# Overlapping the phase boundaries: output projections, down projections, the start of each mixer trip and the end of the query phase

A Trainium2 kernel in raw Bass, reviewed for correctness before it was run.

## The reference

~~~python
import math
import jax, jax.numpy as jnp
from jax import lax
import numpy as np
D_MODEL = 2048
BATCH = 1
SEQ = 256
DEPTH = 2
GDN_HEADS = 8
GDN_HD = 128
GDN_W = GDN_HEADS * GDN_HD
GDN_CONV = 4
GDN_CHUNK = 64
SC_WIDTH = D_MODEL // 2
SC_CONV = 3
NSA_HEADS = 16
NSA_KV = 4
NSA_HD = 128
NSA_Q = NSA_HEADS * NSA_HD
NSA_KVW = NSA_KV * NSA_HD
CMP_LEN = 32
CMP_STRIDE = 16
CMP_HID = 256
SEL_BLOCK = 64
SEL_N = 16
WIN = 512
ATT_QBLK = 128
SEL_QBLK = 32
FORCE_BONUS = 1000.0
ROPE_THETA = 10000.0
D_FF = 5632
FFN_CONV = 3
EPS = 1e-6
NEG = -1e30
AB_COLS = 4 * GDN_W + 2 * GDN_HEADS + 3 * SC_WIDTH
NSA_COLS = NSA_Q + 6 * NSA_KVW + 3 * NSA_HEADS
kernel_name = "hybrid_deltanet_shortconv_nsa_convffn"
def split_cols(t, widths):
    offs = np.cumsum(widths)[:-1].tolist()
    return jnp.split(t, offs, axis=-1)
def rmsnorm(x, w):
    xf = x.astype(jnp.float32)
    y = xf * lax.rsqrt(jnp.mean(xf * xf, axis=-1, keepdims=True) + EPS)
    return (y * w.astype(jnp.float32)).astype(x.dtype)
def l2norm(x):
    return x * lax.rsqrt(jnp.sum(x * x, axis=-1, keepdims=True) + EPS)
def causal_dwconv(x, w):
    K = w.shape[0]
    S = x.shape[1]
    xp = jnp.pad(x, ((0, 0), (K - 1, 0), (0, 0)))
    return sum(xp[:, k:k + S] * w[k] for k in range(K))
def rope_tables(S, dim):
    inv = 1.0 / (ROPE_THETA ** (jnp.arange(0, dim, 2, dtype=jnp.float32) / dim))
    ang = jnp.arange(S, dtype=jnp.float32)[:, None] * inv[None, :]
    return jnp.cos(ang), jnp.sin(ang)
def apply_rope(x, cos, sin):
    x1, x2 = jnp.split(x, 2, axis=-1)
    c = cos[None, :, None, :]
    s = sin[None, :, None, :]
    return jnp.concatenate([x1 * c - x2 * s, x2 * c + x1 * s], axis=-1)
def gated_delta_chunked(q, k, v, g, beta):
    B, H, S, D = q.shape
    C = GDN_CHUNK
    N = S // C
    q = q * (D ** -0.5)
    rs = lambda t: t.reshape((B, H, N, C) + t.shape[3:])
    q, k, v, beta = rs(q), rs(k), rs(v), rs(beta)
    g = jnp.cumsum(rs(g), axis=-1)
    kb = k * beta[..., None]
    vb = v * beta[..., None]
    tril = jnp.tril(jnp.ones((C, C), dtype=bool))
    stril = jnp.tril(jnp.ones((C, C), dtype=bool), -1)
    gdiff = g[..., :, None] - g[..., None, :]
    decay = jnp.where(tril, jnp.exp(jnp.where(tril, gdiff, 0.0)), 0.0)
    Lm = jnp.where(stril, jnp.einsum('bhnid,bhnjd->bhnij', kb, k) * decay, 0.0)
    eye = jnp.eye(C, dtype=jnp.float32)
    T = lax.linalg.triangular_solve(eye + Lm, jnp.broadcast_to(eye, Lm.shape),
                                    left_side=True, lower=True)
    u = T @ vb
    w = T @ (kb * jnp.exp(g)[..., None])
    qk = jnp.where(tril, jnp.einsum('bhnid,bhnjd->bhnij', q, k) * decay, 0.0)
    def step(state, xs):
        qc, kc, uc, wc, gc, ac = xs
        vnew = uc - wc @ state
        o = (qc * jnp.exp(gc)[..., None]) @ state + ac @ vnew
        glast = gc[..., -1]
        kdec = kc * jnp.exp(glast[..., None] - gc)[..., None]
        state = state * jnp.exp(glast)[..., None, None] + jnp.einsum('bhcd,bhce->bhde', kdec, vnew)
        return state, o
    xs = tuple(jnp.moveaxis(t, 2, 0) for t in (q, k, u, w, g, qk))
    s0 = jnp.zeros((B, H, D, D), jnp.float32)
    _, o = lax.scan(step, s0, xs)
    return jnp.moveaxis(o, 0, 2).reshape(B, H, S, D)
def delta_shortconv_mixer(xn, w_in, w_out, conv_qkv, a_log, dt_bias, o_norm, conv_sc):
    B, S, _ = xn.shape
    H, D = GDN_HEADS, GDN_HD
    f32 = jnp.float32
    q, k, v, z, a, b, hb, gb, gc = split_cols(xn @ w_in, [H * D] * 4 + [H] * 2 + [SC_WIDTH] * 3)
    qkv = jax.nn.silu(causal_dwconv(jnp.concatenate([q, k, v], axis=-1), conv_qkv)).astype(f32)
    q, k, v = [t.reshape(B, S, H, D).transpose(0, 2, 1, 3) for t in jnp.split(qkv, 3, axis=-1)]
    g = -jnp.exp(a_log.astype(f32)) * jax.nn.softplus(a.astype(f32) + dt_bias.astype(f32))
    beta = jax.nn.sigmoid(b.astype(f32))
    o = gated_delta_chunked(l2norm(q), l2norm(k), v, g.transpose(0, 2, 1), beta.transpose(0, 2, 1))
    o = rmsnorm(o.transpose(0, 2, 1, 3), o_norm) * jax.nn.silu(z.astype(f32).reshape(B, S, H, D))
    y_a = o.reshape(B, S, H * D).astype(xn.dtype)
    y_b = gb * causal_dwconv(gc * hb, conv_sc)
    return jnp.concatenate([y_a, y_b], axis=-1) @ w_out
def nsa_compress(t, pos, w1, w2):
    B, G, S, D = t.shape
    r = CMP_LEN // CMP_STRIDE
    nc = S // CMP_STRIDE - r + 1
    tr = t.reshape(B, G, S // CMP_STRIDE, CMP_STRIDE, D)
    blocks = jnp.concatenate([tr[:, :, j:j + nc] for j in range(r)], axis=3)
    blocks = (blocks + pos).reshape(B, G, nc, CMP_LEN * D)
    return jax.nn.gelu(blocks @ w1) @ w2
def nsa_compressed_branch(q, kc, vc):
    S = q.shape[3]
    nc = kc.shape[2]
    t = jnp.arange(S)
    valid = (jnp.arange(nc) * CMP_STRIDE + CMP_LEN - 1)[None, :] <= t[:, None]
    s = jnp.einsum('bgrsd,bgcd->bgrsc', q, kc)
    p = jnp.where(valid, jax.nn.softmax(jnp.where(valid, s, NEG), axis=-1), 0.0)
    return jnp.einsum('bgrsc,bgcd->bgrsd', p, vc), p
def nsa_selected_branch(q, k, v, p_cmp):
    B, G, R, S, D = q.shape
    nc = p_cmp.shape[-1]
    ns = S // SEL_BLOCK
    n_sel = min(SEL_N, ns)
    cs = jnp.arange(nc) * CMP_STRIDE
    ss = jnp.arange(ns) * SEL_BLOCK
    ov = jnp.minimum(cs[:, None] + CMP_LEN, ss[None, :] + SEL_BLOCK) - jnp.maximum(cs[:, None], ss[None, :])
    M = (jnp.clip(ov, 0, None) / CMP_STRIDE).astype(jnp.float32)
    score = jnp.einsum('bgrsc,cn->bgsn', p_cmp, M)
    t = jnp.arange(S)
    blk = jnp.arange(ns)
    cur = (t // SEL_BLOCK)[:, None]
    valid = blk[None, :] * SEL_BLOCK <= t[:, None]
    forced = (blk[None, :] == 0) | (blk[None, :] == cur) | (blk[None, :] == cur - 1)
    score = jnp.where(valid, score + jnp.where(forced, FORCE_BONUS, 0.0), NEG)
    _, idx = lax.top_k(score, n_sel)
    kb = k.reshape(B, G, ns, SEL_BLOCK, D)
    vb = v.reshape(B, G, ns, SEL_BLOCK, D)
    nq = S // SEL_QBLK
    q_ch = q.reshape(B, G, R, nq, SEL_QBLK, D).transpose(3, 0, 1, 2, 4, 5)
    i_ch = idx.reshape(B, G, nq, SEL_QBLK, n_sel).transpose(2, 0, 1, 3, 4)
    t_ch = t.reshape(nq, SEL_QBLK)
    bi = jnp.arange(B)[:, None, None, None]
    gi = jnp.arange(G)[None, :, None, None]
    def block(args):
        qb, ib, tb = args
        kg = kb[bi, gi, ib].reshape(B, G, SEL_QBLK, n_sel * SEL_BLOCK, D)
        vg = vb[bi, gi, ib].reshape(B, G, SEL_QBLK, n_sel * SEL_BLOCK, D)
        kpos = (ib[..., None] * SEL_BLOCK + jnp.arange(SEL_BLOCK)).reshape(B, G, SEL_QBLK, n_sel * SEL_BLOCK)
        mask = (kpos <= tb[None, None, :, None])[:, :, None]
        s = jnp.einsum('bgrqd,bgqkd->bgrqk', qb, kg)
        p = jax.nn.softmax(jnp.where(mask, s, NEG), axis=-1)
        return jnp.einsum('bgrqk,bgqkd->bgrqd', p, vg)
    o = lax.map(block, (q_ch, i_ch, t_ch))
    return o.transpose(1, 2, 3, 0, 4, 5).reshape(B, G, R, S, D)
def nsa_window_branch(q, k, v):
    B, G, R, S, D = q.shape
    QB = ATT_QBLK
    KL = WIN + QB
    nb = S // QB
    kp = jnp.pad(k, ((0, 0), (0, 0), (WIN, 0), (0, 0)))
    vp = jnp.pad(v, ((0, 0), (0, 0), (WIN, 0), (0, 0)))
    q_bl = q.reshape(B, G, R, nb, QB, D).transpose(3, 0, 1, 2, 4, 5)
    def block(args):
        qb, i = args
        start = i * QB
        kb = lax.dynamic_slice_in_dim(kp, start, KL, axis=2)
        vb = lax.dynamic_slice_in_dim(vp, start, KL, axis=2)
        tq = start + jnp.arange(QB)
        tk = start - WIN + jnp.arange(KL)
        mask = (tk[None, :] <= tq[:, None]) & (tk[None, :] > tq[:, None] - WIN) & (tk[None, :] >= 0)
        s = jnp.einsum('bgrqd,bgkd->bgrqk', qb, kb)
        p = jax.nn.softmax(jnp.where(mask, s, NEG), axis=-1)
        return jnp.einsum('bgrqk,bgkd->bgrqd', p, vb)
    o = lax.map(block, (q_bl, jnp.arange(nb)))
    return o.transpose(1, 2, 3, 0, 4, 5).reshape(B, G, R, S, D)
def nsa_mixer(xn, w_in, w_out, pos_k, w1_k, w2_k, pos_v, w1_v, w2_v, cos, sin):
    B, S, _ = xn.shape
    H, G, D = NSA_HEADS, NSA_KV, NSA_HD
    R = H // G
    f32 = jnp.float32
    q, kc, vc, ks, vs, kw, vw, gt = split_cols((xn @ w_in).astype(f32), [H * D] + [G * D] * 6 + [3 * H])
    q = apply_rope(q.reshape(B, S, H, D), cos, sin) * (D ** -0.5)
    q = q.reshape(B, S, G, R, D).transpose(0, 2, 3, 1, 4)
    rk = lambda t: apply_rope(t.reshape(B, S, G, D), cos, sin).transpose(0, 2, 1, 3)
    rv = lambda t: t.reshape(B, S, G, D).transpose(0, 2, 1, 3)
    kc, ks, kw = rk(kc), rk(ks), rk(kw)
    vc, vs, vw = rv(vc), rv(vs), rv(vw)
    gates = jax.nn.sigmoid(gt).reshape(B, S, 3, G, R).transpose(2, 0, 3, 4, 1)[..., None]
    kcmp = nsa_compress(kc, pos_k.astype(f32), w1_k.astype(f32), w2_k.astype(f32))
    vcmp = nsa_compress(vc, pos_v.astype(f32), w1_v.astype(f32), w2_v.astype(f32))
    o_cmp, p_cmp = nsa_compressed_branch(q, kcmp, vcmp)
    o_slc = nsa_selected_branch(q, ks, vs, p_cmp)
    o_win = nsa_window_branch(q, kw, vw)
    o = gates[0] * o_cmp + gates[1] * o_slc + gates[2] * o_win
    o = o.transpose(0, 3, 1, 2, 4).reshape(B, S, H * D).astype(xn.dtype)
    return o @ w_out
def conv_ffn(xn, w_gu, conv_w, w_down):
    gate, up = jnp.split(xn @ w_gu, 2, axis=-1)
    return (jax.nn.silu(causal_dwconv(gate, conv_w)) * up) @ w_down
def setup_inputs(seed: int = 0) -> dict:
    key = jax.random.key(seed)
    ks = iter(jax.random.split(key, 32))
    nrm = lambda shape, scale: jax.random.normal(next(ks), shape, jnp.float32) * scale
    NE = (DEPTH + 1) // 2
    NO = DEPTH // 2
    x = nrm((BATCH, SEQ, D_MODEL), 1.0)
    norm_w = 1.0 + nrm((DEPTH, 4, D_MODEL), 0.02)
    ab_w_in = nrm((NE, D_MODEL, AB_COLS), D_MODEL ** -0.5)
    ab_w_out = nrm((NE, GDN_W + SC_WIDTH, D_MODEL), (GDN_W + SC_WIDTH) ** -0.5)
    gdn_conv = nrm((NE, GDN_CONV, 3 * GDN_W), GDN_CONV ** -0.5)
    gdn_a_log = jnp.log(jax.random.uniform(next(ks), (NE, GDN_HEADS), jnp.float32, 1.0, 16.0))
    dt = jnp.exp(jax.random.uniform(next(ks), (NE, GDN_HEADS), jnp.float32, math.log(1e-3), math.log(1e-1)))
    gdn_dt_bias = dt + jnp.log(-jnp.expm1(-dt))
    gdn_norm = 1.0 + nrm((NE, GDN_HD), 0.02)
    sc_conv = nrm((NE, SC_CONV, SC_WIDTH), SC_CONV ** -0.5)
    nsa_w_in = nrm((NO, D_MODEL, NSA_COLS), D_MODEL ** -0.5)
    nsa_w_out = nrm((NO, NSA_Q, D_MODEL), NSA_Q ** -0.5)
    cmp_pos_k = nrm((NO, CMP_LEN, NSA_HD), 0.02)
    cmp_w1_k = nrm((NO, CMP_LEN * NSA_HD, CMP_HID), (CMP_LEN * NSA_HD) ** -0.5)
    cmp_w2_k = nrm((NO, CMP_HID, NSA_HD), CMP_HID ** -0.5)
    cmp_pos_v = nrm((NO, CMP_LEN, NSA_HD), 0.02)
    cmp_w1_v = nrm((NO, CMP_LEN * NSA_HD, CMP_HID), (CMP_LEN * NSA_HD) ** -0.5)
    cmp_w2_v = nrm((NO, CMP_HID, NSA_HD), CMP_HID ** -0.5)
    ffn_w_gu = nrm((DEPTH, D_MODEL, 2 * D_FF), D_MODEL ** -0.5)
    ffn_conv = nrm((DEPTH, FFN_CONV, D_FF), FFN_CONV ** -0.5)
    ffn_w_down = nrm((DEPTH, D_FF, D_MODEL), D_FF ** -0.5)
    return {"x": x, "norm_w": norm_w, "ab_w_in": ab_w_in, "ab_w_out": ab_w_out,
            "gdn_conv": gdn_conv, "gdn_a_log": gdn_a_log, "gdn_dt_bias": gdn_dt_bias,
            "gdn_norm": gdn_norm, "sc_conv": sc_conv, "nsa_w_in": nsa_w_in, "nsa_w_out": nsa_w_out,
            "cmp_pos_k": cmp_pos_k, "cmp_w1_k": cmp_w1_k, "cmp_w2_k": cmp_w2_k,
            "cmp_pos_v": cmp_pos_v, "cmp_w1_v": cmp_w1_v, "cmp_w2_v": cmp_w2_v,
            "ffn_w_gu": ffn_w_gu, "ffn_conv": ffn_conv, "ffn_w_down": ffn_w_down}
def reference(x, norm_w, ab_w_in, ab_w_out, gdn_conv, gdn_a_log, gdn_dt_bias, gdn_norm, sc_conv,
              nsa_w_in, nsa_w_out, cmp_pos_k, cmp_w1_k, cmp_w2_k, cmp_pos_v, cmp_w1_v, cmp_w2_v,
              ffn_w_gu, ffn_conv, ffn_w_down):
    cos, sin = rope_tables(x.shape[1], NSA_HD)
    h = x
    for l in range(DEPTH):
        i = l // 2
        xn = rmsnorm(h, norm_w[l, 0])
        if l % 2 == 0:
            m = delta_shortconv_mixer(xn, ab_w_in[i], ab_w_out[i], gdn_conv[i], gdn_a_log[i],
                                      gdn_dt_bias[i], gdn_norm[i], sc_conv[i])
        else:
            m = nsa_mixer(xn, nsa_w_in[i], nsa_w_out[i], cmp_pos_k[i], cmp_w1_k[i], cmp_w2_k[i],
                          cmp_pos_v[i], cmp_w1_v[i], cmp_w2_v[i], cos, sin)
        h = h + rmsnorm(m, norm_w[l, 1])
        f = conv_ffn(rmsnorm(h, norm_w[l, 2]), ffn_w_gu[l], ffn_conv[l], ffn_w_down[l])
        h = h + rmsnorm(f, norm_w[l, 3])
    return h
_drawn_inputs = setup_inputs
def setup_inputs(seed=0):
    import zlib
    import numpy as np
    out = dict(_drawn_inputs(seed))
    spreads = {}
    factors = {'gdn_norm': 16.08, 'cmp_pos_k': 27.674, 'cmp_pos_v': 4.489}
    for name, (base, spread) in spreads.items():
        noise = np.random.default_rng([zlib.crc32(name.encode()), seed]).standard_normal(out[name].shape)
        drawn = base * np.exp(spread * noise) if base else spread * noise
        out[name] = __import__('jax').numpy.asarray(drawn.astype(out[name].dtype))
    for name, factor in factors.items():
        out[name] = (out[name] * factor).astype(out[name].dtype)
    return out
~~~

## The kernel before

This version passed the check below.

Parts that the change does not touch are left out, as marked.

~~~python
from contextlib import ExitStack
import concourse.bass as bass
from concourse import mybir
F32 = mybir.dt.float32
F32R = mybir.dt.float32r
ACT = mybir.ActivationFunctionType
ALU = mybir.AluOpType
AX = mybir.AxisListType
P = 128
S = 256
D = 2048
KD = D // P
FF = 5632
KF = FF // P
DN_K = KF // 4
HEADS = 8
TT = S // P
LEVELS = 7
NG, NR = 4, 4
WINS = S // 16 - 1
CW = NG * WINS
EPS = 1e-6
NEG = -1e30
SCALE = float(P) ** -0.5
PHASES = ["ab", "qkv", "mix", "out0", "gu0", "dn0", "gate", "kv", "cmp", "q", "out1", "gu1", "dn1"]
N_UNITS = dict(ab=1, qkv=24, mix=32, out0=16, gu0=88, dn0=64, gate=1, kv=24, cmp=8, q=16, out1=16, gu1=88, dn1=64)
N_TILES = dict(N_UNITS, dn0=16, dn1=16, cmp=4)
# ... lines 28 to 33 left out
UNITS = _u
PARAM = {}
# ... lines 36 to 40 left out
N_PARAM = _c
# ... lines 42 to 79 left out
def build(nc, A, out):
# ... lines 81 to 84 left out
    KB = 1024
    with ctx:
        def sem(name):
            return ctx.enter_context(nc.semaphore(name))
# ... lines 89 to 91 left out
        XO = 64 * KB
# ... lines 93 to 95 left out
        MO = 96 * KB
# ... lines 97 to 100 left out
        WO = MO + 88 * KB
        qkv = at("qkv", MO + 32 * KB, [P, 3, 4, 2, S])
        G = MO + 56 * KB
        gb_ = at("gb_", G, [P, TT, P])
        gl = at("gl", G + KB, [P, 6, TT, HEADS])
        X = at("X", G, [P, 4, P])
        PT = at("PT", G + 2 * KB, [P, 4, P])
# ... lines 108 to 182 left out
        R = small("R", [P, S])
# ... lines 184 to 203 left out
        lin = [ctx.enter_context(nc.psum_tensor(f"lin{i}", [P, 512], F32)) for i in range(4)]
        aux = [ctx.enter_context(nc.psum_tensor(f"aux{i}", [P, 512], F32)) for i in range(4)]
# ... lines 206 to 322 left out
        def _(pe):
            def passes(u, bank, hi_, lo_, nk, start, stop, ready=None, slot=None):
# ... lines 325 to 337 left out
                for k in range(nk):
                    m = pe.matmul(bank[:, 0:S], lo[u.half][:, k, :], hi_(k), start=False, stop=stop and k == nk - 1,
                                  skip_group_check=True)
                m.then_inc(s_unit, 1)
                if slot is not None:
                    slot(nk)
            def x_unit(u, t, norm=None, slot=None, last=3):
                after(pe, s_free, t.n - last)
                def ready(k):
                    if norm is not None and k % 4 == 0:
                        sum_squares(norm, k // 4)
# ... lines 349 to 352 left out
                passes(u, lin[t.bank], lambda k: xhl[:, k, 0, :], lambda k: xhl[:, k, 1, :], KD, True, True,
                       ready=ready, slot=slot if norm is None else spread)
            def x_pair(units, tiles, norm):
                after(pe, s_free, tiles[1].n - 3)
                for u in units:
                    pe.wait_ge(s_lo, u.n + 1)
                def product(e, w, x, q, first=False, done=None, last=False):
                    for k in range(4 * q, 4 * q + 4):
                        m = pe.matmul(lin[tiles[e].bank][:, 0:S], (lo if w else hi)[units[e].half][:, k, :],
                                      xhl[:, k, x, :], start=first and k == 0, stop=last and k == KD - 1,
                                      skip_group_check=True)
                    if done is not None:
                        m.then_inc(done, 1)
                for q in range(3):
                    pe.wait_ge(s_xhi, 4 * norm + q + 1)
# ... lines 368 to 403 left out
            def turn_ab():
                pe.wait_ge(s_free, T0["ab"] + 1)
                for t in range(TT):
                    m = pe.transpose(aux[2][:, t * P:(t + 1) * P], abf[:, t * P:(t + 1) * P], ident)
# ... lines 408 to 424 left out
            def norms(n):
                pe.wait_ge(g["dq"], n + 1)
                for k in range(2):
                    m = pe.matmul(lin[2 + k][:, :], ones, dqk[:, 4 * k:4 * k + 4, :], start=True, stop=True)
                m.then_inc(g["qb"], 1)
            for j in range(4):
                plan = {(1, 15): turn_ab, (2, KD): lambda: column_sums(0, 0), (3, KD): lambda: column_sums(1, 1)}
# ... lines 432 to 440 left out
            for j in range(4):
                qkv_unit(j, 5, lambda k, j=j: first[j, k](0) if (j, k) in first else None)
            def mix(i):
                n = i + 1
                def turn():
                    pe.wait_ge(g["kn"], n)
                    pe.wait_ge(g["vw"], n)
                    for q in range(4):
# ... lines 449 to 452 left out
                def grams():
                    pe.wait_ge(g["kb"], n)
                    for bank, rhs in ((aux[0], kb), (aux[1], qn)):
                        for q in range(4):
# ... lines 457 to 523 left out
                    pe.wait_ge(g["do"], n)
                    pe.matmul(aux[0][:, :], ones, do_[:, :, :], start=True, stop=True).then_inc(g["ob"], 1)
                plan = {0: [turn], 1: [grams], 16: [first_v], 17: [state], 18: [second_v], 19: [outputs],
                        20: [out_norm], 21: [out_scale], 22: [lambda: spread(n)], 23: [lambda: norms(n)]}
                for l in range(LEVELS):
                    plan[2 + 2 * l] = [lambda l=l: inv_a(l)]
                    plan[3 + 2 * l] = [lambda l=l: inv_b(l)]
                for j in range(8):
                    x_unit(Unit("mix", j, i, 8), Tile("mix", j, i, 8, bank=(j + 1) % 2), last=1,
                           slot=lambda k, j=j: [f() for f in plan.get(3 * j + {7: 0, 15: 1, 16: 2}.get(k, 99), [])])
            with pe.Fori(0, 4) as i:
                mix(i)
            def out_phase(phase):
                def tiles(i):
                    for j in range(4):
                        t = Tile(phase, j, i)
                        after(pe, s_free, t.n - 3)
                        passes(Unit(phase, j, i), lin[t.bank], lambda k: yhl[:, k, 0, :],
                               lambda k: yhl[:, k, 1, :], KD, True, True)
                pe.wait_ge(s_ylo, 12 if phase == "out0" else 28)
                with pe.Fori(0, 4) as i:
                    tiles(i)
            def up_phase(phase, norm):
                x_pair([Unit(phase, j) for j in range(2)], [Tile(phase, j) for j in range(2)], norm)
                x_unit(Unit(phase, 2), Tile(phase, 2), slot=lambda k: factors(norm) if k == 7 else None)
                x_unit(Unit(phase, 3), Tile(phase, 3))
                with pe.Fori(1, 22) as i:
                    for j in range(4):
                        x_unit(Unit(phase, j, i), Tile(phase, j, i))
            def down_phase(phase, layer):
                pe.wait_ge(s_midlo, KF * (layer + 1))
                with pe.Fori(0, 8) as i:
                    for a in range(2):
                        t = Tile(phase, a, i, 2)
                        pe.wait_ge(s_free, t.n - 1)
                        for q in range(4):
                            passes(Unit(phase, 4 * a + q, i, 8), lin[t.bank],
                                   lambda k: mid[:, DN_K * q + k, 0, :], lambda k: mid[:, DN_K * q + k, 1, :],
                                   DN_K, q == 0, q == 3)
            def junction(j):
                pe.wait_ge(s_ssq, 17 * j)
                for t in range(TT):
                    m = pe.matmul(aux[1][:, t:t + 1], ssq[:, t * P:(t + 1) * P], ones[:, 0:1],
                                  start=True, stop=True, skip_group_check=True)
                m.then_inc(s_post, 1)
                pe.wait_ge(s_pbc2, j)
                pe.matmul(aux[1][:, 0:S], ones, diag[0], start=True, stop=True).then_inc(s_pbc, 1)
            out_phase("out0")
            junction(1)
            up_phase("gu0", 1)
            down_phase("dn0", 0)
            junction(2)
            x_pair([Unit("gate", 0), Unit("kv", 0)], [Tile("gate", 0), Tile("kv", 0)], 2)
            def kv(i):
                for j in range(8):
# ... lines 579 to 582 left out
                    if j == 2 and peeled:
                        pe.wait_ge(s_free, T0["gate"] + 1)
                        for t in range(TT):
                            m = pe.transpose(aux[1][:, t * P:(t + 1) * P], gts[:, t * P:(t + 1) * P], ident)
# ... lines 587 to 590 left out
            def turn_v(i, g_):
                pe.wait_ge(s_free, Tile("kv", 4 + g_, i, 8).n + 1)
                after(pe, ns["vk"], 4 * i + g_ - 1)
                for t in range(TT):
# ... lines 595 to 599 left out
            for kind in range(2):
# ... lines 601 to 603 left out
                for ht in range(2):
                    t = Tile("cmp", 2 * kind + ht)
                    pe.wait_ge(s_free, t.n - 3)
                    for q in range(2):
                        u = Unit("cmp", 4 * kind + 2 * ht + q)
                        pe.wait_ge(s_hi, u.n + 1)
                        for k in range(KD):
                            m = pe.matmul(lin[t.bank][:, 0:S], hi[u.half][:, k, :], window(16 * q + k),
                                          start=q == 0 and k == 0, stop=False, skip_group_check=True)
                        m.then_inc(s_wh, 1)
                        pe.wait_ge(s_lo, u.n + 1)
                        for k in range(KD):
                            m = pe.matmul(lin[t.bank][:, 0:S], lo[u.half][:, k, :], window(16 * q + k),
                                          start=False, stop=q == 1 and k == KD - 1, skip_group_check=True)
                        m.then_inc(s_unit, 1)
            def compressed():
                pe.wait_ge(ns["h1"], 2)
# ... lines 621 to 630 left out
            def scores(h, g_, r):
# ... lines 632 to 638 left out
                pe.matmul(aux[1][:, :], qs[:, r, P:S], kt[:, 1:3, g_, :], start=True, stop=True).then_inc(ns["sc"], 1)
            def turn_p(h):
                pe.wait_ge(ns["p"], h + 1)
                after(pe, ns["pta"], h)
# ... lines 643 to 651 left out
            def values(h, g_, r):
# ... lines 653 to 660 left out
                pe.matmul(o_[:, 0:S], vcs[0:WINS, :], ptc[0:WINS, :], start=False, stop=True,
                          skip_group_check=True).then_inc(ns["pv"], 1)
            def queries(i):
                for j in range(4):
                    def slot(k, j=j):
                        if k == 3 and (j > 1 or not isinstance(i, int)):
                            turn_p(4 * i + j - 2)
                        if k == 8 and (j > 0 or not isinstance(i, int)):
                            scores(4 * i + j - 1, i if j > 0 else i - 1, (j - 1) % 4)
                        if k == 13 and (j > 1 or not isinstance(i, int)):
                            values(4 * i + j - 2, i if j > 1 else i - 1, (j - 2) % 4)
                    t = Tile("q", j, i, bank=j % 2)
                    pe.wait_ge(s_free, t.n - 1)
                    passes(Unit("q", j, i), lin[t.bank], lambda k: xhl[:, k, 0, :], lambda k: xhl[:, k, 1, :],
                           KD, True, True, slot=slot)
                    if j == 0 and isinstance(i, int):
                        compressed()
            queries(0)
            with pe.Fori(1, 4) as i:
                queries(i)
            scores(15, 3, 3)
            turn_p(14)
            values(14, 3, 2)
            turn_p(15)
            values(15, 3, 3)
            out_phase("out1")
            junction(3)
            up_phase("gu1", 3)
            down_phase("dn1", 1)
            junction(4)
        @block.scalar
        def _(act):
            def split(u, nk=KD, lo_done=True):
                act.wait_ge(s_w[u.raw], u.loads)
                after(act, s_wh, u.n - 1)
                after(act, s_lo, u.n - 1)
                act.activation(hi[u.half][:, 0:nk, :], raw[u.raw][:, 0:nk, :], ACT.Copy).then_inc(s_hi, 1)
            def norm(nn, group, then):
                w = normw[:, 2 * nn, :]
                for q in range(4):
                    group(q)
# ... lines 702 to 713 left out
            split(Unit("ab", 0))
            norm(0, lambda q: act.wait_ge(s_x[q], 16), lambda: split(Unit("ab", 1)))
            factors(0)
            split(Unit("ab", 2))
            def qkv_tiles(i, squares=True, also=None):
                for j in range(4):
# ... lines 720 to 726 left out
                    tiles = qkv[:, :, :, :, :].rearrange("p a b c t -> p (a b c) t")
                    act.activation(tiles[:, c, :], cv[j % 2][:, :], ACT.Silu).then_inc(s_silu, 1)
                    if square:
                        act.activation(sqt[(j + 1) % 2][:, :], tiles[:, c - 1, :], ACT.Square).then_inc(g["sq"], 1)
                    if also is not None and j in also:
                        also[j]()
# ... lines 733 to 760 left out
            qkv_tiles(5, False, {1: lambda: take_spread(0)})
            def mix(i):
                n = i + 1
                act.activation(vw[:, :, :], qkv[:, 2, i, :, :], ACT.Copy).then_inc(g["vw"], 1)
                def exps():
                    act.wait_ge(g["dt"], n)
# ... lines 767 to 769 left out
                def zsilu():
                    act.wait_ge(s_free, Tile("mix", 1, i, 8).n + 1)
                    act.activation(zs[:, :, :], zs[:, :, :], ACT.Silu).then_inc(g["zs2"], 1)
                def yev(l):
# ... lines 774 to 816 left out
                    off = U0[phase] + j + per * i + 2
                    if off >= UNITS:
                        return
                    nk = DN_K if any(U0[x] <= off < U0[x] + N_UNITS[x] for x in ("dn0", "dn1")) else KD
                else:
                    nk = DN_K if phase[:2] == "dn" else KD
                split(Unit(phase, j + 2, i, per), nk)
            def take_out(t, u, m, j, b):
                act.wait_ge(s_unit, u.n + 1)
                act.wait_ge(s_ssq, 17 * (j - 1) + 1 + m)
                act.activation(sqd[b][:, :], lin[t.bank][:, 0:S], ACT.Square).then_inc(s_msq, 1)
                act.activation(mout[:, m, :], lin[t.bank][:, 0:S], ACT.Copy, scale=norm1[:, 2 * j - 1, m, :]).then_inc(s_free, 1)
            def out_phase(phase, jn):
                def tiles(i):
                    for j in range(4):
                        u, t = Unit(phase, j, i), Tile(phase, j, i)
                        take_out(t, u, 4 * i + j, jn, j % 2)
                        if not isinstance(i, int) or j < 3:
                            look(phase, j, i)
                with act.Fori(0, 3) as i:
                    tiles(i)
                tiles(3)
            def up_phase(phase, layer):
                def pairs(i):
                    for a in range(2):
                        c = 2 * i + a
                        if not isinstance(i, int) or 4 * i + 2 * a > 0:
                            look(phase, 2 * a, i)
                        act.wait_ge(s_conv, 24 + KF * layer + c + 1)
                        after(act, s_mid, KF * layer + c - 1)
                        act.activation(sil[a][:, :], cv[a][:, :], ACT.Silu).then_inc(s_silu, 1)
                        look(phase, 2 * a + 1, i)
                        act.wait_ge(s_mid, KF * layer + c + 1)
                        act.activation(mid[:, c, 0, :], mf[a][:, :], ACT.Copy).then_inc(s_midhi, 1)
                factors(2 * layer + 1)
                act.wait_ge(s_hstore, 16 * (2 * layer + 1))
                pairs(0)
                with act.Fori(1, 21) as i:
                    pairs(i)
                pairs(21)
            def down_phase(phase, jn):
                def tiles(i):
                    for a in range(2):
                        for q in range(4):
# ... lines 861 to 869 left out
            def junction(j, u=None):
                act.wait_ge(s_post, j)
                act.activation(tiny[:, 2:4], aux[1][:, 0:2], ACT.Sqrt, bias=eps, scale=1.0 / D).then_inc(s_root, 1)
                if j < 4:
                    split(Unit(u, 1))
                    norm(j, lambda q: act.wait_ge(s_hn, 4 * (j - 1) + q + 1), lambda: split(Unit(u, 2)))
            out_phase("out0", 1)
            junction(1, "gu0")
# ... lines 878 to 881 left out
            def swap(t, u, b):
                act.wait_ge(s_unit, u.n + 1)
                act.activation(up[b][0:64, :], lin[t.bank][64:128, 0:S], ACT.Copy)
                act.activation(up[b][64:128, :], lin[t.bank][0:64, 0:S], ACT.Copy).then_inc(ns["swap"], 1)
            def kv(i):
                for j in range(8):
# ... lines 888 to 909 left out
            for kind in range(2):
                for ht in range(2):
                    for q in range(2):
                        j = 4 * kind + 2 * ht + q
                        if q == 1:
                            t = Tile("cmp", 2 * kind + ht)
                            act.wait_ge(s_unit, U0["cmp"] + j + 1)
                            act.activation(half[ht][:, :], lin[t.bank][:, CW:2 * CW], ACT.Copy).then_inc(s_half, 1)
                        look("cmp", j)
                act.wait_ge(s_free, T0["cmp"] + 2 * kind + 2)
                act.activation(h1[:, 2 * kind:2 * kind + 2, :], h1[:, 2 * kind:2 * kind + 2, :],
                               ACT.Gelu_apprx_tanh).then_inc(ns["h1"], 1)
# ... lines 922 to 924 left out
            def exps(h):
# ... lines 926 to 933 left out
                m.then_inc(ns["ex"], 1)
            def take_p(h):
                act.wait_ge(ns["tp"], h + 1)
                act.activation(pt[:, :, 0:P], aux[2][:, 0:S].rearrange("p (b t) -> p b t", b=2), ACT.Copy)
# ... lines 938 to 940 left out
            def take_o(h, r):
                act.wait_ge(ns["pv"], h + 1)
                after(act, s_ylo, 12 + h - 1)
                act.activation(of[r % 2][:, :], lin[2 + r % 2][:, 0:S], ACT.Copy)
                act.activation(yhl[:, h, 0, :], lin[2 + r % 2][:, 0:S], ACT.Copy).then_inc(ns["oc"], 1)
            def group(g_):
                after(act, ns["pv"], 4 * g_)
# ... lines 948 to 953 left out
                    if j > 0 or not isinstance(i, int):
                        split(Unit("q", j + 1, i))
                        exps(4 * i + j - 1)
                    if j > 1 or not isinstance(i, int):
                        take_o(4 * i + j - 2, (j - 2) % 4)
                    if j == 1:
                        group(i)
                    query(j, i)
                    if j == 0 and isinstance(i, int):
                        act.wait_ge(ns["k2"], 1)
                        act.activation(kc_[:, :, :], aux[0][:, 0:CW], ACT.Copy)
                        act.activation(vc_[0:WINS, :, :], aux[1][0:WINS, :], ACT.Copy).then_inc(ns["kc"], 1)
            queries(0)
            with act.Fori(1, 4) as i:
                queries(i)
            exps(15)
            take_p(14)
            take_o(14, 2)
            split(Unit("q", 17))
            take_p(15)
            take_o(15, 3)
            out_phase("out1", 3)
            junction(3, "gu1")
            up_phase("gu1", 1)
            down_phase("dn1", 4)
            junction(4)
        @block.vector
        def _(dve):
            def split(u, nk=KD):
                dve.wait_ge(s_hi, u.n + 1)
                after(dve, s_unit, u.n - 1)
                dve.tensor_tensor(lo[u.half][:, 0:nk, :], raw[u.raw][:, 0:nk, :],
                                  hi[u.half][:, 0:nk, :].bitcast(F32), ALU.subtract).then_inc(s_lo, 1)
            def take(u, t, dst, factor):
                dve.wait_ge(s_unit, u.n + 1)
                dve.tensor_tensor(dst, lin[t.bank][:, 0:S], factor, ALU.mult).then_inc(s_free, 1)
                dve.wait_ge(s_free, t.n + 1)
            def step(ins):
                dve.wait_ge(v_.sem, v_.mark(ins))
            def norm_low(nn, q):
# ... lines 994 to 998 left out
                ins.then_inc(s_xlo, 1)
            def diagonal(cols, dst, roots, count, done):
                dve.wait_ge(roots, count)
                step(dve.reciprocal(cols, cols))
                for t in range(dst.shape[1]):
                    ins = dve.tensor_scalar(dst[:, t, :], ident, cols[:, t:t + 1], None, ALU.mult)
                ins.then_inc(done, 1)
            for b in range(2):
                dve.memset(cbuf[b][:, :], 0.0)
# ... lines 1008 to 1024 left out
                    if k < taps - 1:
                        step(ins)
                    elif last is not None:
                        ins.then_inc(last, 1)
                    else:
                        step(ins)
            def qkv_tiles(i, also=None):
                for j in range(4):
                    t = Tile("qkv", j, i, bank=(j + 1) % 2 if isinstance(i, int) and i == 5 else None)
                    c = i * 4 + j
                    if also is not None and j in also:
                        also[j]()
                    take(Unit("qkv", j, i), t, cbuf[j % 2][:, 3:3 + S], rstd[:, :])
                    after(dve, s_silu, c - 1)
                    conv(cv[j % 2][:, :], cbuf[j % 2], lambda k: gconv[:, c, k:k + 1], 4, s_conv)
                    split(Unit("qkv", j + 2, i))
            def gates_first():
                logits = aux[2][:, 0:S].rearrange("p (t c) -> p t c", t=TT)
                dve.wait_ge(g["ab"], 1)
                dve.tensor_tensor(gl[:, 0, :, :], logits[:, :, 0:8], dtb.unsqueeze(1).broadcast_to([P, TT, HEADS]),
                                  ALU.add).then_inc(g["hb"], 1)
            def gates_second():
                a0, a1, a2, a3, a4, a5 = [gl[:, k, :, :] for k in range(6)]
                dve.wait_ge(g["eg"], 1)
                step(dve.tensor_scalar(a3, a1, 1.0, None, ALU.add))
                dve.tensor_scalar(a5, a5, 1.0, None, ALU.add)
                step(dve.scalar_tensor_tensor(a4, a3, -1.0, a1, ALU.add, ALU.subtract))
                dve.reciprocal(bcol.rearrange("p t i a -> p t (i a)"), a5)
                step(dve.reciprocal(a3, a3))
                step(dve.tensor_tensor(a4, a4, a3, ALU.mult))
                step(dve.tensor_tensor(a2, a2, a4, ALU.subtract))
# ... lines 1056 to 1069 left out
                dve.wait_ge(g["kd"], 1)
                dve.tensor_tensor(bge, bge, bcol[:, 1, :, :], ALU.mult)
            dve.memset(gb_[:, :, :], 0.0)
            dve.memset(rc[:, 32:40], 0.0)
            qkv_tiles(0, {1: gates_first, 3: gates_second})
            with dve.Fori(1, 4) as i:
                v_.enter(i, 12, first=1)
                qkv_tiles(i)
                v_.leave(4)
            qkv_tiles(4, {1: gates_third, 3: norm_columns})
            qkv_tiles(5, {0: exp_beta})
            y4 = yhl[:, :, :, :].rearrange("p (i a) l t -> p i a l t", a=2)
            def mix(i):
                n = i + 1
                def qk_norm():
                    dve.wait_ge(g["bcc"], n)
                    for t in range(2):
                        for h in range(2):
                            dve.tensor_scalar(dt_[:, 2 * h + t, :], bc[:, 0, h, t * P:(t + 1) * P],
                                              gcol[:, t, i, h:h + 1], 0.0, ALU.subtract, ALU.min)
                    for h in range(2):
                        ins = dve.tensor_scalar(tiny[:, 48 + h:49 + h], bc[:, 0, h, P - 1:P],
                                                gcol[:, 0, i, h:h + 1], None, ALU.subtract)
                    ins.then_inc(g["dt"], 1)
                    dve.wait_ge(g["qb"], n)
                    dve.scalar_tensor_tensor(qn[:, :, :], qkv[:, 0, i, :, :], SCALE,
                                             lin[2][:, :].rearrange("p (h t) -> p h t", h=2), ALU.mult, ALU.mult)
                    dve.tensor_tensor(kn[:, :, :], qkv[:, 1, i, :, :], lin[3][:, :].rearrange("p (h t) -> p h t", h=2),
                                      ALU.mult).then_inc(g["kn"], 1)
                    dve.wait_ge(g["kn"], n)
                    dve.tensor_tensor(kb[:, :, :], kn[:, :, :], bc[:, 1, :, :], ALU.mult).then_inc(g["kb"], 1)
                    dve.wait_ge(g["eg"], n + 1)
                    dve.tensor_tensor(qg[:, :, :], qn[:, :, P:S], eg[:, :, :], ALU.mult).then_inc(g["qg"], 1)
                def vbs():
                    dve.wait_ge(g["tp"], n)
                    for h in range(2):
                        for t in range(2):
                            q = 2 * h + t
                            dve.tensor_scalar(vb[:, q, :], aux[3][:, q * P:(q + 1) * P], bcol[:, t, i, h:h + 1],
                                              None, ALU.mult)
                        dve.tensor_scalar(kdec[:, h, :], aux[2][:, 2 * h * P:(2 * h + 1) * P],
                                          tiny[:, 50 + h:51 + h], None, ALU.mult)
                        ins = dve.tensor_scalar(kbg[:, h, :], aux[2][:, (2 * h + 1) * P:(2 * h + 2) * P],
                                                bge[:, i, h:h + 1], None, ALU.mult)
                    ins.then_inc(g["vb"], 1)
                def masks():
                    dve.wait_ge(g["kk"], n)
# ... lines 1117 to 1131 left out
                def low(a):
                    dve.wait_ge(s_yhi, 3 * i + 2 * a + 1)
                    dve.tensor_tensor(y4[:, i + 4, a, 1, :], cv[a][:, :], y4[:, i + 4, a, 0, :].bitcast(F32),
                                      ALU.subtract).then_inc(s_ylo, 1)
                def out_scaled():
                    dve.wait_ge(g["ob"], n)
# ... lines 1138 to 1140 left out
                    dve.tensor_tensor(ot[:, :, :], ot[:, :, :], zs[:, :, :], ALU.mult).then_inc(s_yf, 1)
                def out_low():
                    dve.wait_ge(s_yhi, 3 * i + 2)
                    dve.tensor_tensor(y4[:, i, :, 1, :], ot[:, :, :], y4[:, i, :, 0, :].bitcast(F32),
                                      ALU.subtract).then_inc(s_ylo, 1)
                plan = {0: [qk_norm, vbs], 1: [masks], 17: [lambda: low(0)], 20: [out_diag], 23: [out_scaled]}
                for l in range(LEVELS):
                    plan.setdefault(3 + 2 * l, []).append(lambda l=l: inv(l))
                for j in range(8):
                    for s_ in range(3):
                        for f in plan.get(3 * j + s_, []):
                            f()
                    u, t = Unit("mix", j, i, 8), Tile("mix", j, i, 8, bank=(j + 1) % 2)
                    a, w = (j - 2) // 3, (j - 2) % 3
                    if j < 2:
                        take(u, t, zs[:, j, :], rstd[:, :])
                    elif w == 0:
                        take(u, t, up[0][:, :], sqd[0][:, :])
                    elif w == 1:
                        take(u, t, cbuf[a][:, 3:3 + S], up[0][:, :])
                        conv(cv[a][:, :], cbuf[a][:, 1:3 + S], lambda k: sconv[:, i, a, k:k + 1], 3, None)
                    else:
                        take(u, t, up[0][:, :], rstd[:, :])
                        dve.tensor_tensor(cv[a][:, :], cv[a][:, :], up[0][:, :], ALU.mult).then_inc(s_yf, 1)
                    split(Unit("mix", j + 2, i, 8))
                    if j == 7:
                        out_low()
                low(1)
            MIX_STEPS = 8
            with dve.Fori(0, 4) as i:
                v_.enter(i, MIX_STEPS)
                mix(i)
                v_.leave(4)
            def look(phase, j, i=0, per=4):
                if isinstance(i, int):
                    off = U0[phase] + j + per * i + 2
                    if off >= UNITS:
                        return
                    nk = DN_K if any(U0[x] <= off < U0[x] + N_UNITS[x] for x in ("dn0", "dn1")) else KD
                else:
                    nk = DN_K if phase[:2] == "dn" else KD
                split(Unit(phase, j + 2, i, per), nk)
            def add_square(m, j, b):
                dve.wait_ge(s_msq, 16 * (j - 1) + m + 1)
                dve.wait_ge(s_ssq, 17 * (j - 1) + 1 + m)
                dve.tensor_tensor(ssq[:, :], ssq[:, :], sqd[b][:, :], ALU.add).then_inc(s_ssq, 1)
            def out_phase(phase, jn):
                dve.memset(ssq[:, :], 0.0).then_inc(s_ssq, 1)
                def tiles(i):
                    for j in range(4):
                        add_square(4 * i + j, jn, j % 2)
# ... lines 1192 to 1195 left out
                tiles(3)
            def up_phase(phase, layer):
                def pairs(i):
                    for a in range(2):
                        c = 2 * i + a
                        take(Unit(phase, 2 * a, i), Tile(phase, 2 * a, i), cbuf[a][:, 3:3 + S], rstd[:, :])
                        dve.wait_ge(s_silu, 24 + KF * layer + c - 1)
                        conv(cv[a][:, :], cbuf[a][:, 1:3 + S], lambda k: fconv[:, layer, c, k:k + 1], 3, s_conv)
                        if not isinstance(i, int) or 4 * i + 2 * a > 0:
                            look(phase, 2 * a, i)
                        take(Unit(phase, 2 * a + 1, i), Tile(phase, 2 * a + 1, i), up[a][:, :], rstd[:, :])
                        dve.wait_ge(s_silu, 24 + KF * layer + c + 1)
                        after(dve, s_midhi, KF * layer + c - 1)
                        dve.tensor_tensor(mf[a][:, :], sil[a][:, :], up[a][:, :], ALU.mult).then_inc(s_mid, 1)
                        look(phase, 2 * a + 1, i)
                        dve.wait_ge(s_midhi, KF * layer + c + 1)
                        dve.tensor_tensor(mid[:, c, 1, :], mf[a][:, :], mid[:, c, 0, :].bitcast(F32),
                                          ALU.subtract).then_inc(s_midlo, 1)
                dve.wait_ge(s_rs, 2 * layer + 2)
                pairs(0)
                with dve.Fori(1, 21) as i:
# ... lines 1217 to 1220 left out
            def down_phase(phase, jn):
                dve.memset(ssq[:, :], 0.0).then_inc(s_ssq, 1)
                def tiles(i):
                    for a in range(2):
                        for q in range(4):
# ... lines 1226 to 1232 left out
            def junction(j, last, u=None):
# ... lines 1234 to 1237 left out
                dve.wait_ge(s_hload, 16 * j)
                dve.wait_ge(s_free, T0[last] + 16)
                def add(q):
                    m4 = mout[:, 4 * q:4 * q + 4, :]
# ... lines 1242 to 1308 left out
            for kind in range(2):
                for ht in range(2):
                    for q in range(2):
                        if q == 1:
                            t = Tile("cmp", 2 * kind + ht)
                            dve.wait_ge(s_half, 2 * kind + ht + 1)
                            dve.tensor_tensor(h1[:, 2 * kind + ht, :], lin[t.bank][:, 0:CW], half[ht][:, :],
                                              ALU.add).then_inc(s_free, 1)
                        look("cmp", 4 * kind + 2 * ht + q)
            def query(j, i):
# ... lines 1319 to 1344 left out
            def low(h, r):
                dve.wait_ge(ns["oc"], h + 1)
                dve.tensor_tensor(yhl[:, h, 1, :], of[r % 2][:, :], yhl[:, h, 0, :].bitcast(F32),
                                  ALU.subtract).then_inc(s_ylo, 1)
            def queries(i):
                for j in range(4):
                    if j > 0 or not isinstance(i, int):
                        maxima(4 * i + j - 1)
                        split(Unit("q", j + 1, i))
                        weigh(4 * i + j - 1)
                    if j > 1 or not isinstance(i, int):
                        low(4 * i + j - 2, (j - 2) % 4)
                    query(j, i)
            queries(0)
            with dve.Fori(1, 4) as i:
                v_.enter(i, 20, first=1)
                queries(i)
                v_.leave(4)
            maxima(15)
            weigh(15)
            split(Unit("q", 17))
            low(14, 2)
            low(15, 3)
            out_phase("out1", 3)
            junction(3, "out1", "gu1")
            up_phase("gu1", 1)
            down_phase("dn1", 4)
            junction(4, "dn1")
        @block.gpsimd
        def _(pool):
            pool.wait_ge(s_prm, 16)
            pool.wait_ge(s_l0c, 16)
            def select(n):
                pool.tensor_tensor(sel[:, :, :], ones.unsqueeze(1).broadcast_to([P, 4, P]),
                                   onehot[:, n, :].unsqueeze(2).broadcast_to([P, 4, P]), ALU.mult).then_inc(g["sel"], 1)
            def diagonals(n):
# ... lines 1381 to 1406 left out
def layouts(np, a):
    f = np.float32
    def chunks(v):
        v = v.reshape(v.shape[:-1] + (v.shape[-1] // P, P))
        return np.moveaxis(v, -1, 0)
# ... lines 1412 to 1490 left out
def kernel(**inputs):
# ... lines 1492 to 1496 left out
    A = {k[3:]: nc.dram_tensor(k, v.shape, F32, kind="ExternalInput").ap() for k, v in arrays.items()}
    A["residual"] = nc.dram_tensor("residual", (P, KD, S), F32, kind="Internal").ap()
    out = nc.dram_tensor("out", (P, KD, S), F32, kind="ExternalOutput").ap()
# ... lines 1500 to 1503 left out
~~~

## The change

The change removes stalls where one phase hands over to the next. The first output projection starts on the y chunks already finished, the down projection waits for `mid` a quarter at a time, and two output tiles of the second layer are interleaved with the last attention heads. On VectorE, `kn` is produced first in each mixer trip so that the transposes can start sooner, and some low-part splits move off the critical path. The products and their operands are unchanged; only their order and some PSUM banks differ.

~~~diff
--- before.py
+++ after.py
@@ -535,14 +535,20 @@
                 mix(i)
             def out_phase(phase):
                 def tiles(i):
                     for j in range(4):
-                        t = Tile(phase, j, i)
-                        after(pe, s_free, t.n - 3)
+                        peeled = isinstance(i, int)
+                        def ready(k):
+                            if peeled and j == 0 and k in (0, 6, 14, 15):
+                                pe.wait_ge(s_ylo, {0: 9, 6: 11, 14: 11, 15: 12}[k])
+                        if peeled and phase == "out1" and j < 2:
+                            continue
+                        t = Tile(phase, j, i, bank=j if phase == "out1" else None)
+                        after(pe, s_free, t.n - (1 if phase == "out0" and peeled and j == 0 else 3))
                         passes(Unit(phase, j, i), lin[t.bank], lambda k: yhl[:, k, 0, :],
-                               lambda k: yhl[:, k, 1, :], KD, True, True)
-                pe.wait_ge(s_ylo, 12 if phase == "out0" else 28)
-                with pe.Fori(0, 4) as i:
+                               lambda k: yhl[:, k, 1, :], KD, True, True, ready=ready if phase == "out0" else None)
+                tiles(0)
+                with pe.Fori(1, 4) as i:
                     tiles(i)
             def up_phase(phase, norm):
                 x_pair([Unit(phase, j) for j in range(2)], [Tile(phase, j) for j in range(2)], norm)
                 x_unit(Unit(phase, 2), Tile(phase, 2), slot=lambda k: factors(norm) if k == 7 else None)
@@ -550,14 +556,14 @@
                 with pe.Fori(1, 22) as i:
                     for j in range(4):
                         x_unit(Unit(phase, j, i), Tile(phase, j, i))
             def down_phase(phase, layer):
-                pe.wait_ge(s_midlo, KF * (layer + 1))
                 with pe.Fori(0, 8) as i:
                     for a in range(2):
                         t = Tile(phase, a, i, 2)
                         pe.wait_ge(s_free, t.n - 1)
                         for q in range(4):
+                            pe.wait_ge(s_midlo, KF * layer + DN_K * (q + 1))
                             passes(Unit(phase, 4 * a + q, i, 8), lin[t.bank],
                                    lambda k: mid[:, DN_K * q + k, 0, :], lambda k: mid[:, DN_K * q + k, 1, :],
                                    DN_K, q == 0, q == 3)
             def junction(j):
@@ -677,13 +683,39 @@
                         compressed()
             queries(0)
             with pe.Fori(1, 4) as i:
                 queries(i)
+            done = 12
+            def out_part(j, w, x, chunks, signal=None):
+                for k in chunks:
+                    m = pe.matmul(lin[j][:, 0:S], (lo if w else hi)[Unit("out1", j).half][:, k, :], yhl[:, k, x, :],
+                                  start=w == 0 and x == 0 and k == 0, stop=w == 1 and k == KD - 1, skip_group_check=True)
+                if signal is not None:
+                    m.then_inc(signal, 1)
+            early, late = range(done), range(done, KD)
+            pe.wait_ge(s_free, T0["q"] + 15)
+            pe.wait_ge(s_ylo, 12 + done)
+            pe.wait_ge(s_hi, U0["out1"] + 1)
+            out_part(0, 0, 0, early)
+            turn_p(14)
+            out_part(0, 0, 1, early)
             scores(15, 3, 3)
-            turn_p(14)
+            pe.wait_ge(s_lo, U0["out1"] + 1)
+            out_part(0, 1, 0, early)
             values(14, 3, 2)
+            pe.wait_ge(s_free, T0["q"] + 16)
+            pe.wait_ge(s_hi, U0["out1"] + 2)
+            out_part(1, 0, 0, early)
+            out_part(1, 0, 1, early)
             turn_p(15)
+            pe.wait_ge(s_lo, U0["out1"] + 2)
+            out_part(1, 1, 0, early)
             values(15, 3, 3)
+            pe.wait_ge(s_ylo, 28)
+            for j in range(2):
+                out_part(j, 0, 0, late)
+                out_part(j, 0, 1, late, s_wh)
+                out_part(j, 1, 0, late, s_unit)
             out_phase("out1")
             junction(3)
             up_phase("gu1", 3)
             down_phase("dn1", 1)
@@ -828,9 +860,9 @@
                 act.activation(mout[:, m, :], lin[t.bank][:, 0:S], ACT.Copy, scale=norm1[:, 2 * j - 1, m, :]).then_inc(s_free, 1)
             def out_phase(phase, jn):
                 def tiles(i):
                     for j in range(4):
-                        u, t = Unit(phase, j, i), Tile(phase, j, i)
+                        u, t = Unit(phase, j, i), Tile(phase, j, i, bank=j if phase == "out1" else None)
                         take_out(t, u, 4 * i + j, jn, j % 2)
                         if not isinstance(i, int) or j < 3:
                             look(phase, j, i)
                 with act.Fori(0, 3) as i:
@@ -965,12 +997,12 @@
                         act.activation(vc_[0:WINS, :, :], aux[1][0:WINS, :], ACT.Copy).then_inc(ns["kc"], 1)
             queries(0)
             with act.Fori(1, 4) as i:
                 queries(i)
+            take_p(14)
+            split(Unit("q", 17))
             exps(15)
-            take_p(14)
             take_o(14, 2)
-            split(Unit("q", 17))
             take_p(15)
             take_o(15, 3)
             out_phase("out1", 3)
             junction(3, "gu1")
@@ -1036,9 +1068,10 @@
                         also[j]()
                     take(Unit("qkv", j, i), t, cbuf[j % 2][:, 3:3 + S], rstd[:, :])
                     after(dve, s_silu, c - 1)
                     conv(cv[j % 2][:, :], cbuf[j % 2], lambda k: gconv[:, c, k:k + 1], 4, s_conv)
-                    split(Unit("qkv", j + 2, i))
+                    if not isinstance(i, int) or i < 5 or j < 3:
+                        split(Unit("qkv", j + 2, i))
             def gates_first():
                 logits = aux[2][:, 0:S].rearrange("p (t c) -> p t c", t=TT)
                 dve.wait_ge(g["ab"], 1)
                 dve.tensor_tensor(gl[:, 0, :, :], logits[:, :, 0:8], dtb.unsqueeze(1).broadcast_to([P, TT, HEADS]),
@@ -1081,8 +1114,11 @@
             y4 = yhl[:, :, :, :].rearrange("p (i a) l t -> p i a l t", a=2)
             def mix(i):
                 n = i + 1
                 def qk_norm():
+                    dve.wait_ge(g["qb"], n)
+                    dve.tensor_tensor(kn[:, :, :], qkv[:, 1, i, :, :], lin[3][:, :].rearrange("p (h t) -> p h t", h=2),
+                                      ALU.mult).then_inc(g["kn"], 1)
                     dve.wait_ge(g["bcc"], n)
                     for t in range(2):
                         for h in range(2):
                             dve.tensor_scalar(dt_[:, 2 * h + t, :], bc[:, 0, h, t * P:(t + 1) * P],
@@ -1090,15 +1126,14 @@
                     for h in range(2):
                         ins = dve.tensor_scalar(tiny[:, 48 + h:49 + h], bc[:, 0, h, P - 1:P],
                                                 gcol[:, 0, i, h:h + 1], None, ALU.subtract)
                     ins.then_inc(g["dt"], 1)
-                    dve.wait_ge(g["qb"], n)
                     dve.scalar_tensor_tensor(qn[:, :, :], qkv[:, 0, i, :, :], SCALE,
                                              lin[2][:, :].rearrange("p (h t) -> p h t", h=2), ALU.mult, ALU.mult)
-                    dve.tensor_tensor(kn[:, :, :], qkv[:, 1, i, :, :], lin[3][:, :].rearrange("p (h t) -> p h t", h=2),
-                                      ALU.mult).then_inc(g["kn"], 1)
                     dve.wait_ge(g["kn"], n)
                     dve.tensor_tensor(kb[:, :, :], kn[:, :, :], bc[:, 1, :, :], ALU.mult).then_inc(g["kb"], 1)
+                    split(Unit("mix", 1, i, 8))
+                    dve.wait_ge(g["kb"], n)
                     dve.wait_ge(g["eg"], n + 1)
                     dve.tensor_tensor(qg[:, :, :], qn[:, :, P:S], eg[:, :, :], ALU.mult).then_inc(g["qg"], 1)
                 def vbs():
                     dve.wait_ge(g["tp"], n)
@@ -1161,17 +1196,18 @@
                         conv(cv[a][:, :], cbuf[a][:, 1:3 + S], lambda k: sconv[:, i, a, k:k + 1], 3, None)
                     else:
                         take(u, t, up[0][:, :], rstd[:, :])
                         dve.tensor_tensor(cv[a][:, :], cv[a][:, :], up[0][:, :], ALU.mult).then_inc(s_yf, 1)
-                    split(Unit("mix", j + 2, i, 8))
-                    if j == 7:
-                        out_low()
+                    if j < 7:
+                        split(Unit("mix", j + 2, i, 8))
+                out_low()
                 low(1)
             MIX_STEPS = 8
             with dve.Fori(0, 4) as i:
                 v_.enter(i, MIX_STEPS)
                 mix(i)
                 v_.leave(4)
+            split(Unit("out0", 1))
             def look(phase, j, i=0, per=4):
                 if isinstance(i, int):
                     off = U0[phase] + j + per * i + 2
                     if off >= UNITS:
@@ -1360,10 +1396,10 @@
                 v_.enter(i, 20, first=1)
                 queries(i)
                 v_.leave(4)
             maxima(15)
+            split(Unit("q", 17))
             weigh(15)
-            split(Unit("q", 17))
             low(14, 2)
             low(15, 3)
             out_phase("out1", 3)
             junction(3, "out1", "gu1")
~~~

## The check

The check is the build for the chip, then a run in the instruction-level simulator with its race detector on. The run must end, and the outputs must be finite and agree with the reference within bounds. The ways it can end:

A. it passes
B. a data race: two accesses to the same memory (SBUF, PSUM or DRAM) that nothing orders, a PSUM bank conflict among them
C. a semaphore race: a wait that different increments can meet, or an increment or clear that is not ordered with a wait and can change what the wait sees
D. deadlock or hang: instructions wait on each other for ever, whether the build finds the cycle, the simulator stops, or the run times out
E. NaN or inf turns up in an output or on the way
F. wrong values: finite, but they differ from the reference by more than the check allows
G. a read of memory that was never written or still holds another tile's data, or an access out of bounds
H. the build refuses the kernel: no space, an operand or instruction that the hardware rules do not allow, or a check of the builder such as low-precision accumulation
I. the chip stops the program with an error

## The review, before the run

**out0 started early.** `s_ylo` rises three times per mixer trip, all on VectorE.
- The order is `low(0)` (chunk 8+2i), `out_low` (chunks 2i and 2i+1), then `low(1)` (chunk 9+2i).
- Value 9 covers chunks 0–5 and 8–13. Value 11 adds 14, 6 and 7. Value 12 adds 15.
- The table `{0: 9, 6: 11, 14: 11, 15: 12}` matches this. Each low part follows its high part through `s_yhi`.
- With T0 = 57, tile 0 lands in lin[1], last used by mixer tile 55. That needs `s_free` ≥ 56, which is the `t.n - 1` special case.
- Tile 1 (lin[2]) comes after the wait for 12, as before. Unit 0 cannot finish before that wait, so ScalarE's first `s_free` increment still follows VectorE's last.

**qk_norm reorder.** `kn` now precedes the `dt` operations and `qn`, so `g["kn"]` covers less than it did.
- `turn` waits for `kn` and `vw` and fills aux[2] and aux[3], the banks `vbs` reads. lin[2], still to be read by `qn`, is not touched there.
- `grams` waits for `kb`, which follows `qn`.
- The old `kn` also implied `bcc`, and so ScalarE's read of the spread bank. `vw` covers that if `take_spread` precedes it in ScalarE's stream. It visibly does on trip 0; later trips are in omitted lines.
- `qg` reads `qn`, and the added `dve.wait_ge(g["kb"], n)` closes that hazard.
- Overwriting `kn` is safe: `qb` for this trip follows all of the previous trip's PE reads.

**Moved splits.** The sequence stays contiguous.
- qkv trip 5 stops at mix 0. Each trip splits mix 1 in `qk_norm`, then 2–8. `split(Unit("out0", 1))` follows the loop.
- Mix 1's split sits before the `eg` wait. If ScalarE splits mix 2 before its exponentials, there is still no cycle.
- `split` makes no `step` mark, so `MIX_STEPS = 8` holds.

**down_phase.** The waits are 44·layer + 11(q+1), and quarter q reads chunks 11q to 11q+10. The first tile's last quarter still waits for all 44. Its `s_free` wait keeps the banks safe.

**out1 head.**
- `s_ylo` ≥ 24 means heads 0–11, exactly `early`. `late` follows 28.
- lin[0] was last q tile 14 and lin[1] q tile 15; the waits for T0+15 and T0+16 match.
- One `start` per bank occurs at k = 0. The interleaved `values` go to lin[2] and lin[3], so the zero region described in the Trainium skill's "PSUM — Partial Sum Buffer" is not shared.
- `s_wh` and `s_unit` each rise once per unit, in order. Neither hi/lo half is replaced before then.

**Tail deadlock.**
- PE runs turn 14, scores 15, values 14, turn 15, values 15.
- ScalarE runs take_p 14, split 17, exps 15, take_o 14, take_p 15, take_o 15.
- VectorE runs maxima 15, split 17, weigh 15, low 14, low 15.
- Each wait points to something already issued. Besides its own unit's `s_w` and `s_hi`, split 17 needs only q15's `s_wh`, `s_unit` and `s_lo`.

**Bank renaming for out1.** PE and ScalarE both use `bank=j`.
- Tiles 2 and 3 follow `s_ylo` 28, so `take_o` has finished with lin[2] and lin[3].
- gu1 tile 0 (n = 238) takes lin[2], now last used by tile 236, while `x_pair` waits only for `s_free` 236.
- That count alone is too small. `junction(3)` closes it: ScalarE's last Copy precedes its Sqrt, then `s_root`, the diagonal and `s_pbc2`. VectorE also waits for `s_free` at T0+16 before the residual add.

**Numerics and builder.** All three products and all 16 chunks are kept. No operand changes shape or dtype.

The place that deserves the least trust is `g["kn"]` moving ahead of `bcc`, because some of its consumers are in omitted lines.

Chances: A 86, B 5, C 1, D 4, E 0.5, F 2, G 1, H 0.5, I 0.

Forecast: A

## The result

The version passed the check.

## Which parts matter

Each of these was run through the same check:

- the change without its part at lines 539 to 554 (from `t = Tile(phase, j, i)`) of the kernel before: failed with a data race ("RaceCondition: Single-core race (core 0) / WRITE(hi0_53) without proper synchronization with prior op READ(hi0_53) which is PE instruction #13126, but this WRITE is only synchronized with PE instructions through #13112. / Prior Instruction I-5428 :  PE Matmult out=[dt.float32@lin2_set:[[512, 128], [1, 256]]] in=[dt.float32r@yhl_60_set+256:[[8192, 128], [1, 256]], dt.float32r@hi0_53_set:[[2048, 128], [1, 128]]] start_tensor_calc=False stop_tensor_calc=False tile_size=(128, 128) tile_position=(0, 0) ")
- the change without its part at lines 560 to 686 (from `passes(Unit(phase, 4 * a + q, i, 8), lin[t.bank],`) of the kernel before: deadlocked ("DeadlockException: Deadlock detected! / simulate(): machine quiescent with 40 timeline(s) still parked — deadlock: /   core 0 I-10544: parked on SemWait { wait: SyncWait { sync_type: semaphore, id: 130, ant_name: Some("s_msq"), wait_mode: sem_ge_reg, wait_value: None, wait_reg: Some("DVE_tmp_10540") }, receive_overhead_ns: 11 }")
- the change without its part at lines 1094 to 1167 (from `dve.wait_ge(g["qb"], n)`) of the kernel before: failed with a data race ("RaceCondition: Single-core race (core 0) / WRITE(kn_87) without proper synchronization with prior op WRITE(kn_87) which is DVE instruction #188, but this WRITE is only synchronized with DVE instructions through #186. / Prior Instruction I-9047 : DVE TensorTensor out=[dt.float32@kn_87_set:[[512, 128], [1, 512]]] in=[dt.float32@qkv_64_set:R[DVE_tmp_9054][[6144, 128], [1, 512]], dt.float32@lin3_set:[[512, 128], [1, 512]]] op=AluOpType.mult  update:S[g_kn]++1")

## Why

The change holds because each early start brings its own wait or count. The three left-out runs show that several of its edits only work together.

**out1 tiles 0 and 1.** `out_part` computes them in the tail, and `if peeled and phase == "out1" and j < 2: continue` skips them in `out_phase`. Each unit therefore raises `s_wh` and `s_unit` once.
- With lines 539 to 554 restored, the old loop runs all four tiles of each trip, so these two units run twice and both counts run ahead. The gate `after(act, s_wh, u.n - 1)` in `split` can then open while PE still reads the half. The reported race, a WRITE of `hi0_53` against a matmul reading it, fits this. That run also restores PE's default banks and the full `s_midlo` wait, so it does not isolate the double run.
- With lines 560 to 686 left out, nobody computes the two units.
  - In code order, PE skips them and comes to unit 2, whose weights ScalarE splits in `look` after `take_out` of tile 0.
  - That `take_out` waits for `s_unit` of unit 0, and VectorE's `add_square` waits for `s_msq` from the same `take_out`.
  - So VectorE waits for ScalarE, ScalarE for PE, and PE for ScalarE.
  - The message names only `s_msq` and a VectorE register; the placement in out1 is inferred from the code.

**Banks of out1.** The last query tiles sit in lin[0] and lin[1], and `values(14)` and `values(15)` write lin[2] and lin[3]. With `bank=j` the open sums stay in lin[0] and lin[1]. PE and ScalarE were renamed together; renaming one alone would make ScalarE read another bank than PE wrote (no run isolates this). Tiles 2 and 3 follow `pe.wait_ge(s_ylo, 28)`. gu1 reuses lin[2] behind VectorE's `dve.wait_ge(s_free, T0[last] + 16)`, which precedes the residual sums that the `s_xhi` waits in `x_pair` rest on.

**out0 tile 0.** It starts at `s_ylo` 9, before the last mixer trip has drained. T0["out0"] is 57, and lin[1] last held mixer tile 55, so `s_free` must reach 56. That is the special `t.n - 1`; the ordinary `t.n - 3` would give 54 and let PE write under VectorE's read (not run). The table 9, 11, 11, 12 follows the order `low(0)`, `out_low`, `low(1)`.

**kn first.** `qn` carries no increment of its own. Before, `kn` followed it, so the wait on `g["kn"]` covered it. Now the added `dve.wait_ge(g["kb"], n)` covers the read of `qn` by `qg`, because `kb` follows `qn`. Dropping that line alone was not run. With lines 1094 to 1167 left out, `kn` is written twice on VectorE and the detector reports the second write as unordered. Code order on VectorE was therefore not enough for this check. The Trainium skill's "VectorE: DVE Perf Modes" says the same of a same-engine read after write on the chip.

**Splits.** Mixer unit 1 moves into `qk_norm`, units 2 to 8 stay under `if j < 7`, qkv trip 5 stops one earlier, and `split(Unit("out0", 1))` follows the loop. The sequence has no gap and no repeat. One split too many or too few would shift `s_lo` against `u.n` for all later units (no run isolates this).

**Not settled.** No run isolates the quarter waits in `down_phase`, the `ready` table, the tail reordering on ScalarE and VectorE, or the `kb` wait. The deadlocked run also lacked every `s_midlo` wait of `down_phase`, yet reported a deadlock rather than a race. That may mean other waits imply them, but it is no proof.

## On a chip

Nothing shown ran on a chip, so neither the speed gained nor the behaviour under real engine timing is established. The half-finished sums in lin[0] and lin[1] rest on the zero region being one 2 KiB bank in the written quadrants, which the Trainium skill's "PSUM — Partial Sum Buffer" reports as measured on trn2. The remaining ordering rests on the semaphores in the code.

## The review in hindsight

The forecast was right. What decided it was counting rather than trusting the new order: T0 = 57 with lin[1] last used by tile 55, the `s_ylo` steps 9, 11 and 12 against the chunks they release, and "`s_wh` and `s_unit` each rise once per unit, in order."

The review also saw that the count in `x_pair` alone was too small for gu1 and found the junction that closes it. It saw too that `qn` had lost its cover when `kn` moved ahead of it, and named the added wait on `g["kb"]` as the repair.

One small gap is that it never named the `continue` in `out_phase` as the partner of `out_part`. Its line on single increments depends on that pairing. The two left-out runs in that area show a race when the skip is missing and a deadlock when the replacement is missing.

Its least-trusted place, `g["kn"]` ahead of `bcc`, did not fail. The run with that area partly left out failed over a doubled write of `kn`, which says nothing about that worry.

## What to carry to other kernels

When work is moved out of a loop into an earlier stretch, check that the loop skips exactly what was moved. In the runs above, a skip without the replacement deadlocked, and the replacement without the skip raced on a weight buffer. When a producer is moved ahead of its neighbours, list what its semaphore used to cover by position and find the wait that covers each now. Off TensorE, do not rely on code order alone between two conflicting compute accesses of one engine: the detector reported two VectorE writes of one buffer with no wait between them that covered the first.
